# A change to a kernel

A Trainium2 kernel in raw Bass. Each change is traced through the code before it is run; then its result is given, and at the end why.

## The inputs

From the reference program:

~~~python
D_MODEL = 2048
BATCH = 1
SEQ = 256
DEPTH = 1
MIX_WIDTH = D_MODEL
RWKV_WIDTH = MIX_WIDTH // 2
RWKV_HEAD = 64
RWKV_HEADS = RWKV_WIDTH // RWKV_HEAD
DECAY_LORA = 64
AAA_LORA = 64
GATE_LORA = 160
RWKV_LN_EPS = 64e-5
ATT_WIDTH = MIX_WIDTH - RWKV_WIDTH
ATT_HEAD = 128
ATT_HEADS = ATT_WIDTH // ATT_HEAD
ATT_KV_HEADS = 2
IDX_HEADS = 16
IDX_HEAD = 64
TOPK_MAX = 256
Q_BLOCK = 128
ROPE_THETA = 500000.0
N_MEM = 256
CROSS_HEADS = 4
CROSS_HEAD = 128
D_FF = 4 * D_MODEL
NORM_EPS = 1e-5
RWKV_SPLITS = (RWKV_WIDTH, RWKV_WIDTH, RWKV_WIDTH, DECAY_LORA, AAA_LORA, GATE_LORA)
ATT_SPLITS = (ATT_WIDTH, ATT_KV_HEADS * ATT_HEAD, ATT_KV_HEADS * ATT_HEAD,
              IDX_HEADS * IDX_HEAD, IDX_HEAD, IDX_HEADS)
RWKV_COLS = sum(RWKV_SPLITS)
ATT_COLS = sum(ATT_SPLITS)
IN_COLS = RWKV_COLS + ATT_COLS
GRID_W = 64
CTX_LEN = 256
N_MIXERS = 3
N_MOD = 6
EPS = 1e-6
NEG_INF = -1e30
D_FF_2 = 5632
FFN_CONV = 3
CHUNK = 128
A_WIDTH = 2 * D_MODEL
A_GROUPS = 16
NA_HEADS = 16
def setup_inputs(seed=0):
    out = dict(first_inputs(seed))
    for name, value in second_inputs(seed + 1).items():
        if name != "x":
            out[name + "_2"] = value
    return out
def setup_inputs(seed=0):
    import zlib
    import numpy as np
    out = dict(_drawn_inputs(seed))
    spreads = {}
    factors = {'a0': 3.11,
     'k_k': 3.615,
     'lnx_w': 5.928,
     'lnx_b': 6.297,
     'norm_cross': 8.0,
     'norm_mem': 8.0,
     'norm_mlp': 7.546,
     'ffn_conv_b_2': 5.219}
    for name, (base, spread) in spreads.items():
        noise = np.random.default_rng([zlib.crc32(name.encode()), seed]).standard_normal(out[name].shape)
        drawn = base * np.exp(spread * noise) if base else spread * noise
        out[name] = jnp.asarray(drawn.astype(out[name].dtype))
    for name, factor in factors.items():
        out[name] = (out[name] * factor).astype(out[name].dtype)
    return out
~~~

## The kernel

This version passes the check below. Parts that the changes do not touch are left out, as marked.

~~~python
from contextlib import ExitStack
import numpy as np
import concourse.bass as bass
from concourse import mybir
F32 = mybir.dt.float32
F32R = mybir.dt.float32r
I32 = mybir.dt.int32
U8 = mybir.dt.uint8
ALU = mybir.AluOpType
ACT = mybir.ActivationFunctionType
AX_X = mybir.AxisListType.X
P = 128
T = 256
# ... lines 14 to 17 left out
CH = 64
# ... lines 19 to 34 left out
for _name, _w in [("spare", 24), ("norm_mix", DC), ("norm_cross", DC), ("norm_mem", DC), ("norm_mlp", DC), ("norm_final", DC),
                  ("norm_g0", DC), ("norm_g1", DC), ("final_g", DC), ("c", DC), ("ada_b", 96), ("g_v", AWC),
                  ("conv", FF2C * 8), ("mu", 27), ("w0", RWT), ("a0", RWT), ("k_k", RWT), ("k_a", RWT),
# ... lines 38 to 43 left out
T_LORA, T_KI, T_QI, T_Q, T_KA, T_VA, T_K, T_R, T_V = 0, 3, 4, 12, 20, 22, 24, 32, 40
# ... lines 45 to 47 left out
TW = T + 1
# ... lines 49 to 52 left out
    def wait(self, eng, g, i, name):
        eng.wait_ge(self.sems[g], len(self.names) * i + self.names.index(name) + 1)
    def done(self, ins, g, name):
        assert self.names[self.next[g]] == name, (self.names[self.next[g]], name)
        self.next[g] = (self.next[g] + 1) % len(self.names)
        ins.then_inc(self.sems[g], 1)
def make_mixers(nc, at, sem, A, K, e):
    proj, par, col, one, ps, ident, act_in = (e[x] for x in "proj par col one ps ident act_in".split())
    apart, preload = e["apart"], e["preload"]
    O1, O2, O3 = e["O_HI"], e["O_ACT"] + 16 * K, e["O_KV"]
    lanes = range(2)
# ... lines 64 to 69 left out
    lwa = lambda n, k: lwa0[:, n, k, :] if n < 2 else lwa1[:, n - 2, k, :]
# ... lines 71 to 78 left out
    W = 9 * K
    OP = OR + 36 * K
# ... lines 81 to 85 left out
    aa = temps("aa", [P, T], OT0 + 3 * K, 6 * K, OP + 3 * K, W)
    sg = temps("sg", [P, T], OT0 + 4 * K, 6 * K, OP + 4 * K, W)
# ... lines 88 to 122 left out
    bias = at("bias", [P, 384], e["O_HL"] + 8 * K)
# ... lines 124 to 132 left out
    PA = steps("prep_a", "kq gg root sg aa am e1 e2 ta tb tc")
    PT = steps("prep_t", "kn wa g rb bs tr")
# ... lines 135 to 173 left out
    def lora_act(act):
        act.wait_ge(e["sh_done"], 3)
        act.activation(proj[0:64, T_LORA, 1:TW], proj[0:64, T_LORA, 1:TW], ACT.Tanh).then_inc(pre_a, 1)
        act.activation(proj[:, T_LORA + 1:T_LORA + 3, 1:TW], proj[:, T_LORA + 1:T_LORA + 3, 1:TW], ACT.Sigmoid)\
           .then_inc(pre_a, 1)
    tiles = lambda n: (proj[:, T_R + n, 1:TW], proj[:, T_K + n, 1:TW], proj[:, T_V + n, 1:TW])
# ... lines 180 to 182 left out
    def gpsimd(pool):
# ... lines 184 to 200 left out
        ang, rnd = tp[:, 0, :], tp[:, 1, :]
        evacuated = lambda n: pool.wait_ge(e["evac_done"], 8 + 4 * n)
        def swap_halves(name, tile, last=None):
            if last:
                ID.wait(pool, 0, 0, last)
            g, half, starts = SWAPPED[name][0], 8 if name[0] == "r" else 16, (0, CH) if name[0] == "r" else (0,)
            for a in starts:
                for to, fr in ((a, a + half), (a + half, a)):
                    pool.dma_start(rt[g][to:to + half, :, :], proj[fr:fr + half, tile:tile + 2, 1:TW]).then_inc(swapped[g], 16)
        for q in range(4):
            if q == 3:
                pool.wait_ge(rt_zero, 3)
                evacuated(1)
                for a in (0, CH):
                    pool.dma_start(kd[a:a + CH, 0, :], proj[0:CH, T_KI, 1:TW]).then_inc(kd_in, 16)
                    for to, fr in ((0, 8), (8, 0)):
                        pool.dma_start(kd[a + to:a + to + 8, 1, :], proj[fr:fr + 8, T_KI, 1:TW]).then_inc(kd_in, 16)
                evacuated(2)
                swap_halves("r0", T_QI)
                swap_halves("r1", T_QI + 2)
            link(pool.tensor_scalar(ang, tp[:, 2, :], col("inv_freq", q // 2), None, ALU.mult))
            cosine = q % 2 == 0
            link(pool.tensor_scalar(rnd, ang, 1 / two_pi, 0.25 if cosine else 0.0, ALU.mult, ALU.add))
            link(pool.tensor_scalar(rnd, rnd, magic, None, ALU.add))
            link(pool.tensor_scalar(rnd, rnd, -magic, None, ALU.add))
            for c in (c1, c2, c3):
                link(pool.tensor_scalar(tab[:, q, :], rnd, -c, None, ALU.mult))
                link(pool.tensor_tensor(ang, ang, tab[:, q, :], ALU.add))
            link(pool.tensor_scalar(ang, ang, np.pi / 2 if cosine else 0.0, 3.1415925, ALU.add, ALU.min))
            link(pool.tensor_scalar(tab[:, q, :], ang, -3.1415925, None, ALU.max))
        evacuated(3)
        swap_halves("r2", T_QI + 4, "r0q")
        swap_halves("r3", T_QI + 6, "r1q")
        evacuated(4)
        swap_halves("q0", T_Q, "r2q")
        swap_halves("q1", T_Q + 2, "r3q")
        evacuated(5)
        swap_halves("q2", T_Q + 4, "q0q")
        swap_halves("q3", T_Q + 6, "q1q")
        evacuated(6)
        swap_halves("k0", T_KA, "q2q")
        ID.wait(pool, 0, 0, "a711")
        for b, (src, pre) in enumerate(((sc, "c"), (bias, "d"))):
            if b:
                JD.wait(pool, 0, 0, "bi")
            for tb in range(2):
                v = src[:, 0:P] if tb == 0 else src[:, P:384]
                JP.done(pool.affine_select(out=v, in_=v, pattern=[[-1, P * (tb + 1)]], compare_op=ALU.is_ge,
                                           fill=-1e30, base=P * tb, channel_multiplier=1), 0, f"{pre}{tb}")
        for k in range(8):
            HD.wait(pool, 0, 0, f"rc{k}")
            for b, name in enumerate("ab"):
                v = sm[k][:, 0:P] if b == 0 else sm[k][:, P:384]
                HP.done(pool.tensor_scalar(v, v, sx_[:, k, 2 + b:3 + b], None, ALU.mult), 0, f"n{name}{k}")
    BANKS = [dict(kn=lambda g: 2 * g, wa=lambda g: 2 * g + 1, g=lambda g: 2 * g, rb=lambda g: 4 + 2 * g, bs=lambda g: 2 * g,
                  tr=lambda g: 2 * g, tv=lambda g: 2 * g + 1),
             dict(kn=lambda g: 4 * g + 2, wa=lambda g: 4 * g + 3, g=lambda g: 4 * g + 2, rb=lambda g: 4 * g + 2,
                  bs=lambda g: 4 * g + 3, tr=lambda g: 4 * g + 2, tv=lambda g: 4 * g + 3)]
    def bank(i, g, what):
        return ps[:, BANKS[i > 0][what](g), :]
    def spread_bank(i, g):
        return ps[:, 4 * g + 3, 0:T] if i < 3 else ps[:, 4 * g + 1, T:2 * T]
    def sums_of(i, g):
        return bank(i, g, "kn")[:, 0:4]
    def squares_k_a(act, i):
        for g in lanes:
            n = 2 * i + g
            if i:
                PT.wait(act, g, i - 1, "kn")
            PA.done(act.activation(kq[i][g][:, :], tiles(n)[1], ACT.Square, scale=col("k_k", n)), g, "kq")
    def gate_a(act, i):
        for g in lanes:
            PT.wait(act, g, i, "g")
            PA.done(act.activation(gg[2 * (i % 2) + g][:, :], bank(i, g, "g")[:, T:2 * T], ACT.Copy), g, "gg")
    def root_k_a(act, i):
        for g in lanes:
            q = 2 * (i % 2) + g
            PD.wait(act, g, i, "km")
            PA.done(act.activation(rk[q][:, 0:4], rk[q][:, 0:4], ACT.Sqrt), g, "root")
    def sigmoids_a(act, i):
        for g in lanes:
            n = 2 * i + g
            PT.wait(act, g, i, "wa")
            PA.done(act.activation(sg[i][g][:, :], bank(i, g, "wa")[:, 0:T], ACT.Sigmoid, bias=col("w0", n)), g, "sg")
            PA.done(act.activation(aa[i][g][:, :], bank(i, g, "wa")[:, T:2 * T], ACT.Sigmoid, bias=col("a0", n)), g, "aa")
    def key_gain_a(act, i):
        for g in lanes:
            n = 2 * i + g
            PA.wait(act, g, i, "aa")
            PA.done(act.activation(am[i][g][:, :], aa[i][g][:, :], ACT.Identity, scale=col("k_a", n), bias=omka[:, n:n + 1]),
                    g, "am")
    def decays_a(act, i):
        for g in lanes:
            q = 2 * (i % 2) + g
            PD.wait(act, g, i, "cs")
            PA.done(act.activation(e1[q][:, :, 1:CH + 1], chunks(cs[i][g][:, :]), ACT.Exp, scale=-C_HALF), g, "e1")
            PA.done(act.activation(e2[i][g][:, :], cs[i][g][:, :], ACT.Exp, scale=C_HALF), g, "e2")
    def turned_a(act, i):
        for g in lanes:
            PT.wait(act, g, i, "tr")
            PA.done(act.activation(aw[i][g][:, :, :, 0:CH], by_head(bank(i, g, "tr")[:, 0:T]), ACT.Copy), g, "ta")
            PA.done(act.activation(tm[i][g][:, 0, :, :], bank(i, g, "tr")[:, T:2 * T].rearrange("p (a b) -> p a b", a=2),
                                   ACT.Copy), g, "tb")
            PA.done(act.activation(tm[i][g][:, 1:3, :, :], bank(i, g, "tv").rearrange("p (a b c) -> p a b c", a=2, b=2),
                                   ACT.Copy), g, "tc")
    def scalar(act):
        act.wait_ge(pre_d, 2)
        act.dma_start(lwa1[:, :, :, :], A["lora"][2:8].rearrange("n p b c -> p n b c")).then_inc(lw_in, 16)
        def unit(i):
            for g in lanes:
                CA.done(act.activation(xx[g][:, :, :, :].rearrange("p a b c -> p (a b) c"),
                                       i64.unsqueeze(1).to_broadcast([P, 8, CH]), ACT.Copy), g, "ey")
        def applied_v(i):
            for g in lanes:
                CT.wait(act, g, i, "w")
                CA.done(act.activation(aw[i][g][:, :, :, CH:P], ps[:, 4 * g + 2, 0:T].rearrange("p (h b f) -> p h b f", h=2, b=2),
                                       ACT.Copy), g, "zw")
        def product(i, lv):
            for g in lanes:
                CT.wait(act, g, i, f"p{lv}")
                CA.done(act.activation(pp[g][:, :, :], ps[:, 4 * g, 0:T].rearrange("p (a b) -> p a b", a=4), ACT.Copy),
                        g, f"c{lv}")
        def applied(i):
            for g in lanes:
                CT.wait(act, g, i, "au")
                CA.done(act.activation(pa[g][:, :, :, :], ps[:, 4 * g, :].rearrange("p (a b c) -> p a b c", a=2, b=2),
                                       ACT.Copy), g, "ac")
            for g in lanes:
                CD.wait(act, g, i, "r2")
                CA.done(act.activation(swap(y1[g][:, :]), ps[:, 4 * g + 1:4 * g + 3, P:T].rearrange("p c (b t) -> p c b t", b=2),
                                       ACT.Copy), g, "y1")
        def variance(i):
            for g in lanes:
                YD.wait(act, g, i, "yc")
                YA.done(act.activation(yq[g][:, :], y1[g][:, :], ACT.Square), g, "yq")
            for g in lanes:
                YD.wait(act, g, i, "ve")
                YA.done(act.activation(rv[g][:, 0:4], rv[g][:, 0:4], ACT.Sqrt), g, "vr")
        def high(i):
            for g in lanes:
                for z in lanes:
                    YD.wait(act, z, i, "yg")
                YA.done(act.activation(act_in[:, 2 * i + g, 0:T], yq[g][:, :], ACT.Copy), g, "hi")
        def exponentials(k):
            HD.wait(act, 0, 0, f"ng{k}")
            for b in range(2):
                v = sm[k][:, 0:P] if b == 0 else sm[k][:, P:384]
                HA.done(act.activation(v, v, ACT.Exp, bias=sx_[:, k, b:b + 1], accum_out=sx_[:, k, 2 + b:3 + b]),
                        0, f"e{'ab'[b]}{k}")
        unit(0)
        for i in range(4):
            more = i < 3
            if more:
                squares_k_a(act, i + 1)
            applied_v(i)
            product(i, 1)
            if i:
                high(i - 1)
            product(i, 2)
            if more:
                gate_a(act, i + 1)
                root_k_a(act, i + 1)
            else:
                exponentials(0)
            product(i, 3)
            if more:
                sigmoids_a(act, i + 1)
            else:
# ... lines 369 to 441 left out
    def index_vector(dve, n):
        def d(name, ins, chain=False):
# ... lines 444 to 454 left out
        def add_scores(j):
            IA.wait(dve, 0, 0, f"rl{j}")
            for hd in range(2):
                for b in range(2):
                    s = slice(0, P) if b == 0 else slice(P, 384)
                    d(f"a{j}{hd}{b}", dve.scalar_tensor_tensor(sc[:, s], rel[j % 2][:, hd, s], wi[:, b, 2 * j + hd:2 * j + hd + 1],
                                                               sc[:, s], ALU.mult, ALU.add), b == 1)
        if n == 30:
            IA.wait(dve, 0, 0, "s3")
            rope("r0", T_QI, 2)
            rope("r1", T_QI + 2, 2)
            dve.wait_ge(kd_in, 96)
            d("ki1", dve.tensor_tensor(kd[:, 0, :], kd[:, 0, :], tab[:, 2, :], ALU.mult))
            d("ki2", dve.tensor_tensor(kd[:, 1, :], kd[:, 1, :], tab[:, 3, :], ALU.mult), True)
            d("ki3", dve.tensor_tensor(ki2[:, :], kd[:, 0, :], kd[:, 1, :], ALU.add))
            IT.wait(dve, 0, 0, "wt")
            d("wi", dve.tensor_scalar(wi[:, :, :], ps[:, 3, 0:T].rearrange("p (a b) -> p a b", a=2)[:, :, 64:80], IDX_SCALE,
                                      None, ALU.mult))
            d("z", dve.memset(sc[:, :], 0.0), True)
        if n == 38:
            rope("r2", T_QI + 4, 2)
            rope("r3", T_QI + 6, 2)
            add_scores(0)
        if n == 41:
            add_scores(1)
            add_scores(2)
        if n == 46:
            rope("q0", T_Q, 0)
            rope("q1", T_Q + 2, 0)
            add_scores(3)
        if n == 49:
            add_scores(4)
            add_scores(5)
        if n == 54:
            rope("q2", T_Q + 4, 0)
            rope("q3", T_Q + 6, 0)
            add_scores(6)
        if n == 57:
            add_scores(7)
        if n == 62:
            rope("k0", T_KA, 0)
        if n >= 64:
            select(dve, n - 64)
        if n == 72:
            dve.wait_ge(mk_in, 32)
            dve.tensor_scalar(omka, col("k_a", 0, RWT), -1.0, 1.0, ALU.mult, ALU.add).then_inc(pre_d, 1)
            for q in range(2):
                ins = dve.memset(e1[q][:, :, 0:1], 1.0)
            ins.then_inc(pre_d, 1)
            dve.wait_ge(pre_d, 2)
        if n == 78:
            norm_k_d(dve, 0)
        if n == 80:
            inverse_k_d(dve, 0)
        if n == 86:
            key_d(dve, 0)
            decay_sum_d(dve, 0)
        if n == 88:
            dve.wait_ge(e["sh_done"], MIXED.index(T_R + 1) + 1)
            bonus_d(dve, 0)
        if n == 94:
            dve.wait_ge(e["sh_done"], MIXED.index(T_V + 1) + 1)
            bonus_v_d(dve, 0)
        if n == 95:
            decayed_d(dve, 0); grown_d(dve, 0)
    def select(dve, n):
        def jd(name, ins, chain=False):
            JD.done(ins, 0, name)
            if chain:
                JD.wait(dve, 0, 0, name)
        if n == 0:
            JP.wait(dve, 0, 0, "c1")
            jd("cp", dve.tensor_copy(wk[:, :], sc[:, :]), True)
        r = (n - 1) // 2
        if 1 <= n <= 16 and n % 2:
            for b in range(2):
                if r:
                    JD.wait(dve, 0, 0, f"r{r - 1}{b}")
                jd(f"m{r}{b}", dve.max(m8[:, b, :], wk[:, 0:P] if b == 0 else wk[:, P:384]), True)
                v = wk[:, 0:P] if b == 0 else wk[:, P:384]
                jd(f"r{r}{b}", dve.match_replace(v, m8[:, b, :], v, -3e38))
        if n == 18:
            JD.wait(dve, 0, 0, "r71")
            jd("eq", dve.tensor_scalar(bias[:, :], wk[:, :], -3e38, None, ALU.is_equal), True)
            jd("bi", dve.tensor_scalar(bias[:, :], bias[:, :], 1e30, -1e30, ALU.mult, ALU.add))
# ... lines 540 to 548 stand in the diff
        evacuated = lambda n: pe.wait_ge(e["evac_done"], 8 + 4 * n)
        if (g, s) == (3, 2):
            evacuated(3)
            for b in range(2):
                ins = pe.transpose(ps[:, 3, b * P:(b + 1) * P], proj[:, T_KI, 1 + b * P:1 + (b + 1) * P], ident[:, :])
            IT.done(ins, 0, "wt")
        if (g, s) == (4, 0):
            ID.wait(pe, 0, 0, "wi")
        if (g, s) == (4, 2):
            evacuated(4)
            ID.wait(pe, 0, 0, "ki3")
            scores(0)
        if (g, s) == (4, 5):
            ID.wait(pe, 0, 0, "r1q")
            scores(1)
            IA.wait(pe, 0, 0, "rl0")
            scores(2)
        if (g, s) == (5, 0):
            IA.wait(pe, 0, 0, "rl2")
        if (g, s) == (5, 2):
            evacuated(5)
            ID.wait(pe, 0, 0, "r3q")
            scores(3)
        if (g, s) == (5, 5):
            scores(4)
            IA.wait(pe, 0, 0, "rl3")
            scores(5)
        if (g, s) == (6, 0):
            IA.wait(pe, 0, 0, "rl5")
        if (g, s) == (6, 2):
            evacuated(6)
            scores(6)
        if (g, s) == (6, 5):
            scores(7)
        if (g, s) == (7, 0):
            IA.wait(pe, 0, 0, "rl7")
        if (g, s) == (7, 2):
            evacuated(7)
            for v in range(2):
                for b in range(2):
                    ins = pe.transpose(ps[:, 1, (2 * v + b) * P:(2 * v + b + 1) * P],
                                       proj[:, T_VA + v, 1 + b * P:1 + (b + 1) * P], ident[:, :])
            IT.done(ins, 0, "vt")
        if (g, s) == (8, 0):
            IA.wait(pe, 0, 0, "vt")
        if (g, s) == (9, 2):
            pe.wait_ge(pre_a, 2)
            pe.wait_ge(mk_in, 32)
            pe.wait_ge(lw_in, 16)
            evacuated(9)
            norm_k_t(pe, 0)
            lora_t(pe, 0)
            gate_t(pe, 0)
        if (g, s) == (10, 0):
            for z in lanes:
                PD.wait(pe, z, 0, "km")
                PA.wait(pe, z, 0, "aa")
        if (g, s) == (10, 2):
            evacuated(10)
            spread_k_t(pe, 0)
        if (g, s) == (11, 0):
            for z in lanes:
                PD.wait(pe, z, 0, "kk")
        if (g, s) == (11, 2):
            evacuated(11)
            bonus_t(pe, 0)
        if (g, s) == (11, 7):
            turn_t(pe, 0)
    def pd(dve, i, g, name, ins, chain=False):
        PD.done(ins, g, name)
        if chain:
            PD.wait(dve, g, i, name)
    def norm_k_d(dve, i):
        for g in lanes:
            PT.wait(dve, g, i, "kn")
            if i == 0:
                PA.wait(dve, g, i, "gg")
            pd(dve, i, g, "km", dve.tensor_scalar(rk[2 * (i % 2) + g][:, 0:4], sums_of(i, g), 1e-24, None, ALU.max))
    def inverse_k_d(dve, i):
        for g in lanes:
            q = 2 * (i % 2) + g
            PA.wait(dve, g, i, "root")
            pd(dve, i, g, "kv", dve.reciprocal(rk[q][:, 4:8], rk[q][:, 0:4]))
    def key_d(dve, i):
        for g in lanes:
            n = 2 * i + g
            PT.wait(dve, g, i, "rb")
            pd(dve, i, g, "kk", dve.scalar_tensor_tensor(kk[i][g][:, :], tiles(n)[1], col("k_k", n), bank(i, g, "rb")[:, 0:T],
                                                    ALU.mult, ALU.mult))
    def decay_sum_d(dve, i):
        for g in lanes:
            PA.wait(dve, g, i, "sg")
            pd(dve, i, g, "cs", dve.tensor_tensor_scan(cs[i][g][:, :], m_start, sg[i][g][:, :], 0.0, ALU.mult, ALU.add))
    def bonus_d(dve, i):
        for g in lanes:
            n = 2 * i + g
            PA.wait(dve, g, i, "am")
            pd(dve, i, g, "k2", dve.tensor_tensor(tb[i][g][:, 1, :], tiles(n)[1], am[i][g][:, :], ALU.mult), True)
            pd(dve, i, g, "bp", dve.scalar_tensor_tensor(bp[i][g][:, :], tiles(n)[0], col("r_k", n), tb[i][g][:, 1, :],
                                                    ALU.mult, ALU.mult))
    def bonus_v_d(dve, i):
        for g in lanes:
            PT.wait(dve, g, i, "bs")
            pd(dve, i, g, "bo", dve.tensor_tensor(bo[2 * (i % 2) + g][:, :], bank(i, g, "bs")[:, 0:T], tiles(2 * i + g)[2], ALU.mult))
    def decayed_d(dve, i, which=lanes):
        for g in which:
            q = 2 * (i % 2) + g
            PA.wait(dve, g, i, "e2")
# ... lines 657 to 660 left out
            pd(dve, i, g, "b0", dve.tensor_tensor(tb[i][g][:, 0, :], kk[i][g][:, :], aa[i][g][:, :], ALU.mult))
# ... lines 662 to 669 left out
    def vector(dve):
# ... lines 671 to 675 left out
        def cd(i, g, name, ins, chain=False):
# ... lines 677 to 723 left out
        def yd_(i, g, name, ins, chain=False):
# ... lines 725 to 743 left out
        def normed(i):
            for g in lanes:
# ... lines 746 to 748 left out
                yd_(i, g, "yn", dve.scalar_tensor_tensor(y, y, col("lnx_w", n), spread_bank(i, g), ALU.mult, ALU.mult), True)
                yd_(i, g, "yo", dve.scalar_tensor_tensor(y, y, col("lnx_b", n), bo[q][:, :], ALU.add, ALU.add), True)
# ... lines 751 to 754 left out
                YA.wait(dve, g, i, "hi")
                yd_(i, g, "lo", dve.tensor_tensor(act_in[:, n, T:2 * T], yq[g][:, :], act_in[:, n, 0:T].bitcast(F32),
                                                  ALU.subtract))
        def hd_(name, ins, chain=False):
            HD.done(ins, 0, name)
            if chain:
                HD.wait(dve, 0, 0, name)
        def maxima(k):
            HT.wait(dve, 0, 0, f"s{k}")
            hd_(f"sm{k}", dve.scalar_tensor_tensor(sm[k][:, :], ps[:, (2, 6, 3, 7)[k % 4], 0:384], ATT_SCALE, bias[:, :],
                                                   ALU.mult, ALU.add), True)
            hd_(f"ma{k}", dve.tensor_reduce(sx_[:, k, 0:1], sm[k][:, 0:P], AX_X, ALU.max))
            hd_(f"mb{k}", dve.tensor_reduce(sx_[:, k, 1:2], sm[k][:, P:384], AX_X, ALU.max), True)
            hd_(f"ng{k}", dve.tensor_scalar(sx_[:, k, 0:2], sx_[:, k, 0:2], -1.0, None, ALU.mult))
        for g in lanes:
            masked(0, g)
        first(0)
        for i in range(4):
            more = i < 3
            doubled(i, 1)
            if i:
                low_part(i - 1)
            if more:
                norm_k_d(dve, i + 1)
            else:
                JP.wait(dve, 0, 0, "d1")
                maxima(0)
            doubled(i, 2)
            if more:
                inverse_k_d(dve, i + 1)
            else:
                maxima(1)
            doubled(i, 3)
            if more:
                key_d(dve, i + 1)
            else:
                maxima(2)
            doubled(i, 4)
            if more:
                decay_sum_d(dve, i + 1)
                bonus_d(dve, i + 1)
            else:
                maxima(3)
            doubled(i, 5)
            if more:
                bonus_v_d(dve, i + 1)
                decayed_d(dve, i + 1, (0,))
                grown_d(dve, i + 1, (0,))
            state(i)
            mean(i)
            if more:
                masked(i + 1, 0)
            variance(i)
            if more:
                masked(i + 1, 1)
            inverse(i)
            if more:
                first(i + 1)
            normed(i)
        low_part(3)
        for k in range(10):
            if k < 8:
                HA.wait(dve, 0, 0, f"eb{k}")
                hd_(f"rc{k}", dve.reciprocal(sx_[:, k, 2:4], sx_[:, k, 2:4]))
            if k < 4:
                maxima(k + 4)
            if k >= 2:
                q = k - 2
                HA.wait(dve, 0, 0, f"h{q}")
                hd_(f"lo{q}", dve.tensor_tensor(act_in[:, 8 + q, T:2 * T], ps[:, 4 * (q % 2), 0:T],
                                                act_in[:, 8 + q, 0:T].bitcast(F32), ALU.subtract))
    lora_in = lambda q: proj[:, T_LORA + q, 1:TW]
    rows = lambda c: slice(CH * c, CH * c + CH)
    def norm_k_t(pe, i):
        for g in lanes:
            PA.wait(pe, g, i, "kq")
            if i:
                CA.wait(pe, g, i - 1, "zw")
            for b in range(2):
                ins = pe.matmul(sums_of(i, g)[:, 2 * b:2 * b + 2], kq[i][g][:, b * P:(b + 1) * P], blk[:, 0, 0:P:CH],
# ... lines 835 to 846 stand in the diff
            if i:
                PD.wait(pe, g, i, "km")
            pe.matmul(bank(i, g, "g")[:, T:2 * T], lwa(n, 2), lora_in(1), start=True, stop=False)
            PT.done(pe.matmul(bank(i, g, "g")[:, T:2 * T], lwa(n, 3), lora_in(2), start=False, stop=True), g, "g")
    def spread(pe, out, x):
        for b in range(2):
            for hd in range(2):
                ins = pe.matmul(out[rows(hd), b * P:(b + 1) * P], x[:, 2 * b + hd:2 * b + hd + 1].to_broadcast([P, CH]), ident[:, :],
                         start=True, stop=True)
        return ins
    def spread_k_t(pe, i):
        for g in lanes:
            PD.wait(pe, g, i, "kv")
            if i:
                PA.wait(pe, g, i, "gg")
            PT.done(spread(pe, bank(i, g, "rb")[:, 0:T], rk[2 * (i % 2) + g][:, 4:8]), g, "rb")
    def bonus_t(pe, i):
        for g in lanes:
            PD.wait(pe, g, i, "bp")
            PA.wait(pe, g, i, "aa")
            PT.done(pe.matmul(bank(i, g, "bs")[:, 0:T], blk[:, 0, :], bp[i][g][:, :], start=True, stop=True), g, "bs")
    def turn_t(pe, i, which=lanes):
        for g in which:
            q = 2 * (i % 2) + g
            if i:
                CA.wait(pe, g, i - 1, "y1")
                CD.wait(pe, g, i - 1, "n2")
            PD.wait(pe, g, i, "rt")
            for w, x in enumerate((ar[q], bk[q])):
                for b in range(2):
                    pe.transpose(bank(i, g, "tr")[:, (2 * w + b) * P:(2 * w + b + 1) * P], x[:, 0, b * P:(b + 1) * P],
                                 ident[:, :])
            for b in range(2):
                pe.transpose(bank(i, g, "tv")[:, b * P:(b + 1) * P], bk[q][:, 1, b * P:(b + 1) * P], ident[:, :])
                ins = pe.transpose(bank(i, g, "tv")[:, T + b * P:T + (b + 1) * P],
                                   tiles(2 * i + g)[2][:, b * P:(b + 1) * P], ident[:, :])
            PT.done(ins, g, "tr")
    def tensor(pe):
        mm = pe.matmul
        four = [(hd, b) for hd in range(2) for b in range(2)]
        quads = [(w, b, hd, cc) for w in range(2) for b in range(2) for hd in range(2) for cc in range(2)]
        def chunk_products(i):
            for g in lanes:
                q = 2 * (i % 2) + g
                PA.wait(pe, g, i, "tc")
                if i == 0:
                    PA.wait(pe, 1, i, "tc")
                if i == 0 and g:
                    pe.wait_ge(e["evac_done"], e["p_done"])
                av = ar[q].rearrange("p a (c t) -> p (a c) t", t=CH)
                for w, b, hd, cc in quads:
                    c = 2 * b + cc
                    o = (2 * w + b) * P
                    ins = mm(ps[rows(cc), 4 * g + 2 + hd, o:o + P], bk[q][rows(hd), w, CH * c:CH * c + CH],
                             av[rows(hd), c ^ 1:5 + c:4 + c - (c ^ 1), :], start=True, stop=True)
                CT.done(ins, g, "ll")
        def first(i):
            for g in lanes:
                q = 2 * (i % 2) + g
                if i:
                    YD.wait(pe, g, i - 1, "ve")
                av = ar[q].rearrange("p a (c t) -> p (a c) t", t=CH)
                for turned, b, hd, cc in quads:
                    c = 2 * b + cc
                    o = P * turned + CH * b
                    n_, t_ = av[rows(hd), c ^ 1, :], bk[q][rows(hd), 0, CH * c:CH * c + CH]
                    ins = mm(ps[rows(cc ^ turned), 4 * g + hd, o:o + CH], t_ if turned else n_, n_ if turned else t_,
                             start=True, stop=True)
                CT.done(ins, g, "ln")
        def applied_v(i):
            for g in lanes:
                CD.wait(pe, g, i, "l1")
                for u, (hd, b) in enumerate(four):
                    for cc in range(2):
                        ins = mm(ps[rows(1 - cc), 4 * g + 2, u * CH:(u + 1) * CH], lm[g][rows(cc), hd, 2 + b, 0:CH],
                                 tm[i][g][rows(cc), 2, b, CH * hd:CH * hd + CH], start=True, stop=True)
                CT.done(ins, g, "w")
        def product(i, lv):
            for g in lanes:
                CD.wait(pe, g, i, "t0" if lv == 1 else f"x{lv - 1}")
                for u, (hd, b) in enumerate(four):
                    for cc in range(2):
                        ins = mm(ps[rows(1 - cc), 4 * g, u * CH:(u + 1) * CH], lm[g][rows(cc), hd, b, 0:CH],
                                 xx[g][rows(cc), 0, u, :], start=True, stop=True)
                CT.done(ins, g, f"p{lv}")
        def doubled(i, lv):
            for g in lanes:
                CA.wait(pe, g, i, f"c{lv}")
                if lv > 1:
                    CD.wait(pe, g, i, f"z{lv - 1}")
                for u in range(4):
                    for cc in range(2):
                        k, f = rows(cc), rows(1 - cc)
                        if lv < 5:
                            mm(ps[k, 4 * g, T + u * CH:T + (u + 1) * CH], xx[g][f, 1, u, :], pp[g][f, u, :], start=True, stop=True)
                        ins = mm(ps[f, 4 * g + 1, u * CH:(u + 1) * CH], pp[g][f, u, :], xx[g][f, 1, u, :], start=True, stop=True)
                CT.done(ins, g, f"q{lv}")
        def applied(i):
            for g in lanes:
                CD.wait(pe, g, i, "x5")
                CA.wait(pe, g, i, "zw")
                for u, (hd, b) in enumerate(four):
                    for cc in range(2):
                        f = rows(1 - cc)
                        ins = mm(ps[rows(cc), 4 * g, u * P:(u + 1) * P], xx[g][f, 1, u, :], aw[i][g][f, hd, b, :], start=True, stop=True)
                CT.done(ins, g, "au")
            for g in lanes:
# ... lines 954 to 958 left out
                for b in range(2):
                    o, y = slice(b * CH, b * CH + CH), slice(P + b * CH, P + b * CH + CH)
                    for step in range(3):
                        for hd in range(2):
                            for cc in range(2):
                                k, f, n = rows(cc), rows(hd), 4 * g + 1 + cc
# ... lines 965 to 972 left out
            for g in lanes:
                for step, c, hd in [(0, 1, 0), (0, 2, 0), (0, 1, 1), (0, 2, 1)] + [
                        (step, c, hd) for cs_ in ((0, 1), (2,)) for step in (1, 2) for hd in range(2) for c in cs_]:
                    o, b, f = rows(c % 2), c // 2, rows(hd)
                    bank, n_at = 4 * g + (0 if c == 1 else 3), (1, 1, 2)[c] * CH
                    if step == 0:
                        mm(ps[f, bank, 0:CH], pa[g][o, hd, b, 0:CH], tm[i][g][o, 0, b, f], start=True, stop=True)
                    elif step == 1:
                        mm(ps[f, bank, n_at:n_at + CH], tm[i][g][o, 0, b, f], pa[g][o, hd, b, CH:P], start=True, stop=False)
                    else:
                        ins = mm(ps[f, bank, n_at:n_at + CH], tm[i][g][o, 1, b, f], tm[i][g][o, 2, b, f], start=False, stop=True)
                CT.done(ins, g, "mn")
            for c in (1, 2):
                if c == 2 and i < 3:
                    turn_t(pe, i + 1, (0,))
                for g in lanes:
# ... lines 989 to 991 left out
                    for hd in range(2):
                        f = rows(hd)
# ... lines 994 to 996 left out
            for g in lanes:
                CD.wait(pe, g, i, "s3")
                for hd in range(2):
                    f = rows(hd)
# ... lines 1001 to 1108 left out
    S, R = sum(lens), RING + 1
# ... lines 1110 to 1157 left out
class Lin:
    def __init__(self, n0, g0, lens, iters):
        self.n0, self.g0, self.lens, self.iters, self.S = n0, g0, lens, iters, sum(lens)
# ... lines 1161 to 1168 left out
    def bank(self, g, t):
        return 4 * ((self.g0 + g) % 2) + t
def build(nc, A, out):
# ... lines 1172 to 1180 left out
    def at(name, shape, off, dt=F32, end=None):
# ... lines 1182 to 1186 left out
    O_RAW, O_HI, O_LO, O_XN, O_ACT, O_P = 16 * K, 32 * K, 48 * K, 64 * K, 96 * K, 128 * K
# ... lines 1188 to 1222 left out
    sg = at("sg", [P, T], O_P + 36 * K)
# ... lines 1224 to 1239 left out
    ps = ctx.enter_context(nc.psum_tensor("ps", [P, 8, 512], F32))
    def col(name, j=0, n=1):
        c = COL[name] + j
        return par[:, bass.ds(c, n)] if not isinstance(c, int) else par[:, c:c + n]
# ... lines 1244 to 1287 left out
    stat_bank = {nm: L[ph].bank(0, 0) for nm, ph in [("mix", "w_in"),
                                                     ("mlp", "mlp"), ("final", "a_v"), ("g0", "a_v"),
                                                     ("g1", "ffn")]}
    stat_bank["mem"], stat_bank["cross"] = L["mix_out"].bank(0, 1), L["kv"].bank(1, 0)
    stat_bank["out"] = L["ffn_tail"].bank(10, 0)
# ... lines 1293 to 1305 left out
    mixer = make_mixers(nc, at, sem, A, K, dict(O_HI=O_HI, O_ACT=O_ACT, O_KV=O_KV, proj=proj, par=par,
                                                col=col, one=one, ps=ps, ident=ident, act_in=act_in,
                                                evac_done=evac_done, apart=apart, preload=preload, memx=memx, mem_in=mem_in, par_in=par_in,
                                                O_HL=O_TMP, O_RAW=O_RAW, O_ADA=O_ADA, xn_ready=xn_ready, sh_done=sh_done,
# ... lines 1310 to 1324 left out
    def cross_scalar(act, split):
        split(0, 0)
        preload(act, ACT.Exp)
        for k in range(6):
            if k < 4:
                XD.wait(act, 0, 0, f"ng{k}")
                for b in range(2):
                    XA.done(act.activation(sx[:, k, b, :], sx[:, k, b, :], ACT.Exp,
                                           bias=stx[:, k, b:b + 1], accum_out=stx[:, k, 2 + b:3 + b]), 0, f"e{k}{b}")
# ... lines 1334 to 1404 left out
    def mix_bank(k):
        return uo.bank(k + 1, 0)
    def rstd_scalar(act):
# ... lines 1408 to 1412 left out
        for k in range(4):
            w = slice(4 * k, 4 * k + 4)
            act.activation(wsr[0][:, w, :], wst[:, w, :], ACT.Copy, scale=avs[:, 3, 0:1]).then_inc(w_scaled, 1)
    def rstd_vector(dve):
# ... lines 1417 to 1431 left out
        for k in range(4):
            w = slice(4 * k, 4 * k + 4)
            dve.tensor_scalar(wsr[1][:, w, :], wst[:, w, :], y[:, 1:2], None, ALU.mult).then_inc(v_scaled, 1)
    def shape(dve, k):
        for gr in range(4 * k, 4 * k + 4):
            dve.wait_ge(mixed, gr + 1)
            for q in range(2):
                dve.scalar_tensor_tensor(
                    vmix[:, 2 * gr + q, :].rearrange("p (n t) -> p n t", n=2),
                    ps[:, mix_bank(k) + gr % 4, q * T:(q + 1) * T].rearrange("p (n t) -> p n t", n=2),
                    col("g_v", 2 * gr + q), bsb[:, gr:gr + 1, :].to_broadcast([P, 2, P]), ALU.mult, ALU.add)\
# ... lines 1443 to 1504 left out
    def _(pool):
# ... lines 1506 to 1511 left out
        def sum_squares(nm, part=None):
# ... lines 1513 to 1518 left out
            for m in range(*SQ[nm]) if part is None else part:
# ... lines 1520 to 1524 left out
                if two:
                    acc, new, first = (sg, tg[:, q // 2 % 4, :], q == 1) if q % 2 else (ss, tt[:, q // 2 % 4, :], q == 0)
# ... lines 1527 to 1536 left out
    def _(act):
# ... lines 1538 to 1548 left out
        def half(lin, i, g, t):
            tile_wait(act, lin, i, g, t)
            act.wait_ge(evac_done, lin.tile(i, g, t) + 5)
            act.activation(hl[:, t, :], ps[:, lin.bank(g, t), T:2 * T], ACT.Copy).then_inc(hl_done, 1)
# ... lines 1553 to 1561 left out
        def prepare(nm, shift=None, chunks=range(DC), ahead=None):
            dst, x = act_in if nm == "cross" else xn, sqm if nm == "mem" else tt
            for j in chunks:
# ... lines 1565 to 1568 left out
                act.activation(dst[:, j, 0:T], x[:, j % 4, :], ACT.Identity, bias=b).then_inc(xh_done, 1)
        def residual(nm, i, down):
            def f(g):
                def q(t):
# ... lines 1573 to 1577 left out
                    if nm == "mlp":
                        if j >= 4:
                            act.wait_ge(ss_done, SQ_AT[nm] + 2 * (j - 4) + 2)
                        act.activation(tg[:, t, :], h[:, j, :], ACT.Square, scale=col("norm_final", j)).then_inc(sq_done, 1)
# ... lines 1582 to 1600 left out
        act.activation(silu_c[:, :], col("c", 0, DC), ACT.Silu).then_inc(silu_done, 1)
        def w_in(lin, i, g, t):
            def before(t):
                j = 8 * i + 4 * g + t
                if j in MIXED:
# ... lines 1606 to 1609 left out
                    act.activation(tt[:, c % 4, :], proj[:, j, 0:T], ACT.Identity, bias=zero[:, :], scale=col("mu", mu_of(j)))\
# ... lines 1611 to 1637 left out
        def values(lin, b):
# ... lines 1639 to 1644 left out
            act.activation(vx[:, :, b, :], ps[:, lin.bank(1, 2 * b), :].rearrange("p (a c) -> p a c", a=4), ACT.Copy)\
# ... lines 1646 to 1661 left out
        def rows(nm, sums, n):
            act.wait_ge(ada_red, 1 if nm == "g0" else 3)
            act.activation(sums[0:n, 0, :], ps[0:n, red_bank[nm], :], ACT.Copy).then_inc(row_done, 1)
# ... lines 1665 to 1667 left out
        rows("g0", ada, 16)
# ... lines 1669 to 1673 left out
        def a_v(lin, i, g, b):
# ... lines 1675 to 1682 left out
            act.activation(v, ps[:, lin.bank(g, 2 * b), :].rearrange("p (a c) -> p a c", a=2), ACT.Gelu_apprx_tanh)\
# ... lines 1684 to 1700 left out
        rows("g1", adb, 8)
        split(L["ffn"])(0, 1)
        prepare("g1", 48, ahead=split(L["ffn"]))
        def ffn(nm, up):
            def f(lin, i, g, t):
# ... lines 1706 to 1708 left out
                def middle(t):
# ... lines 1710 to 1714 left out
                    act.activation(yc[:, t, :], zc[:, t, 1:T + 1], ACT.Identity, bias=w(3), scale=w(1))\
# ... lines 1716 to 1729 left out
    def _(dve):
# ... lines 1731 to 1743 left out
        def sum_ada(sums, n0, per=32):
# ... lines 1745 to 1761 left out
        def add(lin, i, g, t, dst):
            dve.wait_ge(hl_done, lin.tile(i, g, t) + 1)
            dve.tensor_tensor(dst, ps[:, lin.bank(g, t), 0:T], hl[:, t, :], ALU.add).then_inc(evac_done, 1)
# ... lines 1765 to 1852 left out
        prepare("mix", h, lambda j: col("norm_mix", j), ahead=split(L["w_in"]))
        dve.wait_ge(silu_done, 1)
        dve.wait_ge(cols_zero, 2)
        dve.tensor_scalar(col("omu", 0, 27), col("mu", 0, 27), -1.0, 1.0, ALU.mult, ALU.add).then_inc(omu_done, 1)
        dve.wait_ge(omu_done, 1)
        def w_in(lin, i, g, t):
            def mix(t):
                j = 8 * i + 4 * g + t
                if j in MIXED:
                    dve.wait_ge(mb_done, MIXED.index(j) + 1)
                    x = proj[:, j, 1:TW]
                    dve.scalar_tensor_tensor(x, x, col("omu", mu_of(j)), tt[:, MIXED.index(j) % 4, :], ALU.mult, ALU.add)\
# ... lines 1865 to 1870 left out
        def mem_norm(i, p):
            if p == MEM_AT:
                norm("mem", EPS_1)
            if MEM_AT < p <= MEM_AT + DC:
                prepare("mem", memx, lambda j: col("norm_mem", j), None, [p - MEM_AT - 1])
        run("mix_out", lambda lin, i, g, t: residual("mix_out", i, 0)(g)(t), mem_norm)
        def cross_norm(i, p):
            if p == CROSS_AT:
                norm("cross", EPS_1)
            if CROSS_AT < p <= CROSS_AT + DC // 2:
                prepare("cross", h, lambda j: col("norm_cross", j), None,
# ... lines 1882 to 1889 left out
        prepare("mlp", h, lambda j: col("norm_mlp", j), ahead=split(L["mlp"]))
# ... lines 1891 to 1906 left out
        def modulation(q0, n, gain, nm):
            dve.tensor_tensor(mod[:, q0:q0 + n].rearrange("p (a t) -> p a t", t=4),
                              ps[:, red_bank[nm], 0:n].rearrange("p (t a) -> p a t", t=4),
                              col("ada_b", q0, n).rearrange("p (a t) -> p a t", t=4), ALU.add).then_inc(mod_done, 1)
# ... lines 1911 to 1913 left out
            dve.scalar_tensor_tensor(mod[:, dst:dst + DC], mod[:, gain:gain + DC], 1.0, col("norm_" + nm, 0, DC),
# ... lines 1915 to 1918 left out
        dve.tensor_tensor(nfg[:, :], mod[:, 96:96 + DC], col("norm_final", 0, DC), ALU.mult).then_inc(mod_done, 1)
        dve.wait_ge(mod_done, 3)
        prepare("g0", h, lambda j: nfg[:, j:j + 1], 0, ahead=split(L["a_v"]))
        def final_norm(i, p):
            if p % 2 == 0 and i < 2:
                j = 8 * i + (p - 6) // 2
                dve.scalar_tensor_tensor(h[:, j, :], h[:, j, :], col("norm_final", j), rstd[:, :], ALU.mult, ALU.mult)\
# ... lines 1926 to 1991 left out
        for j in range(DC):
            if j == 0:
                dve.wait_ge(spread_done, SPREADS.index("out") + 1)
            dve.scalar_tensor_tensor(fin[:, j, :], h[:, j, :], col("final_g", j), scale_of("out"), ALU.mult, ALU.mult)\
               .then_inc(fin_done, 1)
    @block.tensor
    def _(pe):
        pe.sem_inc(slot_used, RING)
        def group(lin, i, g, x, ready, aside=None):
            p0 = lin.ends[g] - lin.lens[g]
            for s in range(lin.lens[g]):
# ... lines 2003 to 2006 left out
                for c in range(2):
# ... lines 2008 to 2011 left out
                    for t in range(4):
                        if first:
                            pe.wait_ge(evac_done, lin.tile(i, g, t) + 1)
                        b = lin.bank(g, t)
                        w = slice(c * 512 + t * P, c * 512 + (t + 1) * P)
# ... lines 2017 to 2024 left out
        def group_by_token(lin, i, g, ready):
            p0 = lin.ends[g] - lin.lens[g]
            for s in range(lin.lens[g]):
                r = (p0 + s) % RING
                pe.wait_ge(lo_done, lin.slot(i, p0 + s) + 1 + RING)
                for c in range(2):
# ... lines 2031 to 2034 left out
                    w = slice(c * 512, (c + 1) * 512)
                    for b in range(2):
                        if first:
                            pe.wait_ge(evac_done, lin.tile(i, g, 2 * b + 1) + 1)
                        out = ps[:, lin.bank(g, 2 * b), :]
# ... lines 2040 to 2054 left out
        def stat(nm, after=None):
# ... lines 2056 to 2063 left out
            for k, x in enumerate((ss, sg) if nm == "final" else (ss,)):
# ... lines 2065 to 2154 left out
def _slots(w, groups):
    rows = w.shape[0]
    outs = []
    for cols in groups:
        parts = [w[:, a:b] if b > a else np.zeros((rows, a - b), w.dtype) for a, b in cols]
        g = np.concatenate(parts, 1) if len(parts) > 1 else parts[0]
        assert g.shape[1] == 512, g.shape
        outs.append(g.reshape(rows // 256, 2, P, 512).transpose(0, 2, 1, 3).reshape(rows // 256, P, SLOT))
# ... lines 2163 to 2166 left out
def _arrays(x):
# ... lines 2168 to 2198 left out
    for name, key in [("norm_mix", "norm_mix"), ("norm_cross", "norm_cross"), ("norm_mem", "norm_mem"),
                      ("norm_mlp", "norm_mlp"), ("w0", "w_decay0"), ("a0", "a0"), ("k_k", "k_k"), ("k_a", "k_a"),
# ... lines 2201 to 2223 left out
    same = i[:, None] // CH == i[None, :] // CH
# ... lines 2225 to 2228 left out
    for hd in range(2):
# ... lines 2230 to 2244 left out
    tiles = lambda w: w.reshape(w.shape[0], RWT, P).transpose(1, 0, 2)
# ... lines 2246 to 2268 left out
~~~

## The check

Each version is built for the chip and then run in the instruction-level simulator with its race detector on. The run must end, and the outputs must be finite and agree with the reference within bounds. A version can fail by a data race, a semaphore race, a deadlock, NaN or inf, wrong values, a read of memory that it has not written, or a refusal by the build. The simulator fills memory that was never written with NaN and refuses most reads of bytes that still belong to an earlier tile.

## Change 1, to the kernel above

~~~diff
--- before.py
+++ after.py
@@ -540,9 +540,9 @@
     def index_tensor(pe, g, s):
         def scores(j):
             o = score_bank(j)
-            for hd in range(2):
-                q = slice(CH * hd, CH * hd + CH)
-                for b in range(2):
+            for b in range(2):
+                for hd in range(2):
+                    q = slice(CH * hd, CH * hd + CH)
                     ins = pe.matmul(ps[:, o + hd, b * P:b * P + P * (b + 1)], proj[q, T_QI + j, 1 + b * P:1 + (b + 1) * P],
                                     ki2[q, 0:P * (b + 1)], start=True, stop=True)
             IT.done(ins, 0, f"h{j}")
@@ -835,12 +835,13 @@
                          start=True, stop=True)
             PT.done(ins, g, "kn")
     def lora_t(pe, i):
-        for g in lanes:
-            n = 2 * i + g
-            if i > 1:
+        for k, g in ((0, 0), (1, 1), (0, 1), (1, 0)):
+            n, r = 2 * i + g, rows(k)
+            if i > 1 and k == g:
                 YD.wait(pe, g, i - 2, "yn")
-            pe.matmul(bank(i, g, "wa")[:, 0:T], lwa(n, 0), lora_in(0), start=True, stop=True)
-            PT.done(pe.matmul(bank(i, g, "wa")[:, T:2 * T], lwa(n, 1), lora_in(0), start=True, stop=True), g, "wa")
+            ins = pe.matmul(bank(i, g, "wa")[:, k * T:(k + 1) * T], lwa(n, k)[r, :], lora_in(0)[r, :], start=True, stop=True)
+            if k != g:
+                PT.done(ins, g, "wa")
     def gate_t(pe, i):
         for g in lanes:
             n = 2 * i + g
~~~

### Trace

1. The hunks, in order.
   - `scores(j)` puts the `b` loop outside and `hd` inside. It touches PSUM banks `o` and `o + 1`, `proj` rows of tile `T_QI + j`, `ki2`, and IT step `h{j}`.
   - `lora_t` replaces the two full-height products per lane with four half-height products in the order `(k, g)` = (0,0), (1,1), (0,1), (1,0). It touches the "wa" banks, `lwa`, `proj` tile `T_LORA`, the `YD` wait on "yn", and PT step "wa".

2. Scores, run by hand. Before, the order was hd0/b0, hd0/b1, hd1/b0, hd1/b1. Now it is b0/hd0, b0/hd1, b1/hd0, b1/hd1. The output is `ps[:, o + hd, b * P:b * P + P * (b + 1)]`: columns 0:128 for b=0 and 128:384 for b=1. The same four regions are written with the same operands. `q` is assigned inside the inner loop before its use.

3. Does the new alternation put two row tiles in one bank? hd=0 contracts rows 0:64 into bank `o`, and hd=1 contracts rows 64:128 into bank `o + 1`. The row tile and the bank change together, so neighbours that may overlap hit different banks. Every product is a complete group with `start=True`. A later start in bank `o` clears only written-bits and leaves the columns 0:128 data intact. `IT.done` sits on b=1/hd=1, the last issued; the Trainium skill's TensorE page states that matmuls complete in program order even across tiles, so the step covers all four. This hunk closes.

4. `lora_t` names and operands. `rows = lambda c: slice(CH * c, CH * c + CH)` stands above `norm_k_t` in the same scope, so `rows(0)` is 0:64 and `rows(1)` is 64:128. `lwa(n, k)` is `lwa0[:, n, k, :]` or `lwa1[:, n - 2, k, :]`, two-dimensional after indexing, and `[r, :]` is legal. Both operands start at partition 0 or 64 together. Contraction over 64 rows with start partition 64 is a legal row tile.

5. Are the values still right with half the rows dropped? `RWKV_SPLITS` gives 64 decay columns then 64 AAA columns in LORA tile 0, and `lora_act` applies Tanh only to `proj[0:64, T_LORA, ...]`. The decay product is k=0, rows 0:64, and the AAA product is k=1, rows 64:128. The old code contracted all 128 rows of the same tile for both, which gives separate results only if the other half of each weight is zero. The packing lines are left out, but the layout agrees with the row choice.

6. Output regions. k=0 writes columns 0:256 and k=1 columns 256:512, which `sigmoids_a` reads as `[:, 0:T]` for w and `[:, T:2 * T]` for a. For i=0 the banks are `2 * g + 1`, so 1 and 3; for i=1, 2, 3 they are `4 * g + 3`, so 3 and 7. The regions match the old ones.

7. Waits and steps. For i=0 and 1 there is no YD wait, as before. For i=2, (0,0) waits YD lane 0 "yn" of unit 0, and (1,1) waits lane 1. Both precede the first write of their lane's bank. For i=3 both wait for unit 1. The last two products have no wait but follow on the same queue. Could the moved wait deadlock? Lane 1's wait now stands before lane 0's "wa" step, yet it asks for a normalisation of unit i - 2, an older unit. Nothing printed makes that depend on "wa" of unit i. This closes.

8. PT counts. (0,1) has k != g and gives lane 1 its "wa"; (1,0) gives lane 0 its own. Each lane gets exactly one, keeping the assert's name order before "g". Lane 1's products are (1,1) then (0,1), and lane 0's are (0,0) then (1,0), so each step follows both by in-order completion.

9. Can two of these products write one bank at once? Run i=1:
   - (0,0): rows 0:64, bank 3, columns 0:256.
   - (1,1): rows 64:128, bank 7, columns 256:512.
   - (0,1): rows 0:64, bank 7, columns 0:256.
   - (1,0): rows 64:128, bank 3, columns 256:512.
   
   Each covers all 128 output partitions. The first pair is disjoint in row groups and in banks. The third differs from the second in row group and shares bank 7 and all four quadrants.

10. What separates the second from the third? No semaphore stands between them. The third needs row groups 0:64, which the first frees; the second began slightly after the first and is still streaming its last columns. The TensorE page gives about 4 ns between starts on different row groups. Completion in order does not stop an overlap. The PSUM page of the Trainium skill says that two TensorE writes from different row tiles of one tiling mode into one bank and quadrant collide.

11. Old code against this: both products per lane contracted all 128 rows, one row tile, so they never ran side by side. The printed half-height products elsewhere keep row tile and bank or quadrant tied: `first` uses `4 * g + hd` with `rows(hd)`, `applied_v` sends `rows(cc)` to `rows(1 - cc)`, and the "mn" list uses bank `4 * g` for odd chunks and `4 * g + 3` for even. The new `lora_t` breaks that tie, at i=0 in banks 1 and 3 and at i=1 to 3 in banks 3 and 7.

12. The fourth product against the first: bank 3 at i=1, rows 64:128 after rows 0:64. It needs the row group of the second, which finishes after the first, but no semaphore stands between that pair either.

13. Weighing. Values, counts, waits and operands hold. An open place is the unguarded pair `(1,1)` then `(0,1)`, two row tiles in one bank with nothing ordering their writes. It recurs for every unit. Whether the detector judges it depends on how it treats row tiles of one engine, which leaves real room for a pass; the forecast is a PSUM bank conflict, met first at unit 0.

Verdict before the run: it fails with a data race (chance of passing: 42 in 100).

### Result

The version failed with a data race.

~~~text
PsumBankConflict: PSUM bank conflict (core 0): PE WRITE(ps) and the earlier PE WRITE(ps) both use PSUM bank 3, partitions 0-31, and nothing orders them: the earlier instruction is PE instruction #1282 and engine PE is only synchronized with PE instructions through #1260. PSUM collision: two Tensor Engine matmuls from different row tiles (stationary operands at SBUF partitions 64 and 0, tiling mode 64x128) write the same PSUM bank quadrant (partitions 0-127 and 0-127) without ordering. The PE array runs different row tiles of one tiling mode concurrently; on trn2 this is NRT error 1004 (PSUM_COLLISION) at 4 or more fp32 columns per matmul and silently wrong sums at 1-2 columns.
Prior Instruction I-15494 :  PE Matmult out=[dt.float32@ps_set+1792:[[4096, 128], [1, 256]]] in=[dt.float32@proj_55_set+789505:[[12336, 64], [1, 256]], dt.float32@lwa0_97_set+66176:[[1024, 64], [1, 128]]] start_tensor_calc=True stop_tensor_calc=True tile_size=(64, 128) tile_position=(64, 0) 
Current Instruction I-15495 :  PE Matmult out=[dt.float32@ps_set+1536:[[4096, 128], [1, 256]]] in=[dt.float32@proj_55_set+1:[[12336, 64], [1, 256]], dt.float32@lwa0_97_set+512:[[1024, 64], [1, 128]]] start_tensor_calc=True stop_tensor_calc=True tile_size=(64, 128) tile_position=(0, 0)  update:S[prep_t1]++1
~~~

## Trying a fix

Steps 10 and 11 found this: I-15494 is `(1,1)` at `ps` offset 1792 and I-15495 is `(0,1)` at 1536, both bank 3 at unit 0. Prior PE #1282 lies beyond synchronized #1260. Each lane's second half must wait for its first half's completion.

~~~diff
--- before.py
+++ after.py
@@ -132,5 +132,5 @@
     PD = steps("prep_d", "km kv kk cs k2 bp bo at b0 bk rt")
     PA = steps("prep_a", "kq gg root sg aa am e1 e2 ta tb tc")
-    PT = steps("prep_t", "kn wa g rb bs tr")
+    PT = steps("prep_t", "kn wh wa g rb bs tr")
     CD = steps("core_d", "l0 l1 x0 t0 x1 z1 x2 z2 x3 z3 x4 z4 x5 r2 mt1 mt2 n0 n1 n2 s2 s3")
     CA = steps("core_a", "ey zw c1 c2 c3 c4 c5 ac y1")
@@ -840,7 +840,8 @@
             if i > 1 and k == g:
                 YD.wait(pe, g, i - 2, "yn")
+            if k != g:
+                PT.wait(pe, g, i, "wh")
             ins = pe.matmul(bank(i, g, "wa")[:, k * T:(k + 1) * T], lwa(n, k)[r, :], lora_in(0)[r, :], start=True, stop=True)
-            if k != g:
-                PT.done(ins, g, "wa")
+            PT.done(ins, g, "wh" if k == g else "wa")
     def gate_t(pe, i):
         for g in lanes:
~~~

Step "wh" is attached to `(0,0)` and `(1,1)`, and both second halves wait for it, so each bank's two row tiles are ordered while the opening pair stays free. Every PT count shifts by name alike, and the assert sees kn, wh, wa, g. The remaining risks are a left-out use of PT by number, zero weight halves that are only likely, and a later conflict between the new row tiles and other products in banks 3 and 7. Chance of passing: 85 in 100.

The patched version passed the check.

The pass bears out the missing order as the fault; the patched version was not run on a chip. The patch cures it: each lane's bank sees its second row tile only after "wh", while both halves and the new order stay. Given up is the overlap of `(1,1)` with `(0,1)`. No run tested `(1,0)` without its wait, or the `scores` hunk alone. No left-out use of PT broke the check.

## Why change 1 failed

The PSUM page of the Trainium skill and the message give the rule: two row tiles of one tiling mode may not write one bank and quadrant at once, even at disjoint columns. Queue order does not supply the separation; completion of the first product does. Before the change each lane's two products contracted all 128 rows, in one row tile, which protected them.

On a chip the fault would do harm: the products are 256 columns wide, and the skill page measured error 1004 from 4 columns up.

The trace in hindsight. The forecast was right, and by the right cause. Steps 10 and 11 decided it, and both hold. The doubt in step 13, whether the detector judges row tiles of one engine, is settled: it does. Step 5 rested on left-out packing lines; the patched version keeps the half-height rows and its values agree with the reference, which supports the row choice. The scores hunk cleared in step 3 stays in the patched version. Whether (1,0) may follow (0,0) without a wait was not run, since the patched version puts a wait there too.

To carry over. Where matmuls use different row tiles, as after a full-height matmul is split into half-height ones, check each pair with different stationary start partitions that may still be in flight together for a shared PSUM bank and quadrant; disjoint columns and in-order completion do not separate them.
